# A change to a kernel

A Trainium2 kernel in raw Bass. Each change is traced through the code before it is run; then its result is given, and at the end why.

## The inputs

From the reference program:

~~~python
D_MODEL = 2048
BATCH = 1
SEQ = 256
DEPTH = 2
HEAD_DIM = 128
N_HEADS = D_MODEL // HEAD_DIM
A_Q_HEADS = N_HEADS // 2
A_KV_HEADS = A_Q_HEADS // 4
A_HALF_WINDOW = 128
B_HEADS = N_HEADS - A_Q_HEADS
B_CONFIGS = ((128, 1), (512, 4), (2048, 16))
C_HEADS = N_HEADS
GRID_W = 64
NA_KH = 8
NA_KW = 16
RMS_EPS = 1e-5
NEG = -1e30
A_Q_COLS = A_Q_HEADS * HEAD_DIM
A_KV_COLS = A_KV_HEADS * HEAD_DIM
B_COLS = B_HEADS * HEAD_DIM
AB_WIDTH = A_Q_COLS + B_COLS
AB_SPLITS = (A_Q_COLS,
             A_Q_COLS + A_KV_COLS,
             A_Q_COLS + 2 * A_KV_COLS,
             A_Q_COLS + 2 * A_KV_COLS + B_COLS,
             A_Q_COLS + 2 * A_KV_COLS + 2 * B_COLS,
             A_Q_COLS + 2 * A_KV_COLS + 3 * B_COLS)
AB_IN_COLS = A_Q_COLS + 2 * A_KV_COLS + 3 * B_COLS + AB_WIDTH
C_WIDTH = C_HEADS * HEAD_DIM
C_IN_COLS = 4 * C_WIDTH
DEPTH_2 = 1
POOL_WINDOWS = (2, 4, 8, 16)
POOL_GROUPS = 4
POOL_GROUP_DIM = D_MODEL // 16
GDN_HEAD_DIM = 128
GDN_CONV = 4
def setup_inputs(seed=0):
    out = dict(first_inputs(seed))
    for name, value in second_inputs(seed + 1).items():
        if name != "x":
            out[name + "_2"] = value
    return out
def setup_inputs(seed=0):
    import zlib
    import numpy as np
    out = dict(_drawn_inputs(seed))
    spreads = {}
    factors = {'ln_ab': 7.675,
     'sink_a': 4.877,
     'ln_c': 8.0,
     'rpb_c': 4.262,
     'norm1_w_2': 3.823,
     'pool_b_2': 64.0,
     'gdn_norm_w_2': 23.605,
     'lru_conv_b_2': 10.573,
     'lru_ba_2': 200.0,
     'lru_bx_2': 198.16,
     'norm2_w_2': 12.386,
     'final_norm_w_2': 22.687,
     'pool_scale_2': 7.782}
    for name, (base, spread) in spreads.items():
        noise = np.random.default_rng([zlib.crc32(name.encode()), seed]).standard_normal(out[name].shape)
        drawn = base * np.exp(spread * noise) if base else spread * noise
        out[name] = __import__('jax').numpy.asarray(drawn.astype(out[name].dtype))
    for name, factor in factors.items():
        out[name] = (out[name] * factor).astype(out[name].dtype)
    return out
~~~

## The kernel

This version passes the check below. Parts that the changes do not touch are left out, as marked.

~~~python
from contextlib import ExitStack
import concourse.bass as bass
from concourse import mybir
F32, FR = mybir.dt.float32, mybir.dt.float32r
ALU, ACT, AX_X = mybir.AluOpType, mybir.ActivationFunctionType, mybir.AxisListType.X
P = 128
S = 256
D = 2048
NT = S // P
NK = D // P
PANEL = 512
QK = 4
# ... lines 13 to 22 left out
FFN_GROUPS = 3
N_AB, N_OUT, N_C, N_IN2, N_FFN = 13, 4, 16, 10, 12
AT_AB = 0
AT_OUT_AB = AT_AB + N_AB
AT_C = AT_OUT_AB + N_OUT
AT_OUT_C = AT_C + N_C
AT_IN2 = AT_OUT_C + N_OUT
AT_OUT2 = AT_IN2 + N_IN2
AT_FFN = AT_OUT2 + N_OUT
IN2_GATES = 3584
AB_KV, AB_BQ, AB_BK, AB_BV, AB_ZC = 1024, 1536, 2560, 3584, 4608
AB_PANELS = ((0, 0), (AB_KV, 16), (512, 4), (AB_BQ, 8), (AB_BK, 20), (AB_BV, 24),
             (AB_BQ + 512, 12), (AB_BK + 512, 28), (AB_BV + 512, 32),
             (AB_ZC, 48), (AB_ZC + 512, 52), (AB_ZC + 1024, 56), (AB_ZC + 1536, 60))
AB_NEEDS = (2, 3, 6, 9)
AB_FIRST_HEAD = {2: 0, 3: 2, 4: 4, 5: 6, 6: 8, 7: 10, 9: 12, 10: 14}
Z_TILE = 48
C_SIX = ((4, 8, 0), (20, 8, 2), (36, 8, None), (8, 40, 4), (24, 28, 6), (40, 16, None))
IN2_PANELS = (0, 7, 8, 9, 1, 2, 3, 4, 5, 6)
U0, Q0, K0, V0, Z0, XR0, GR0, CONV0, SPARE0 = 0, 4, 10, 16, 22, 28, 34, 40, 58
SQ0 = CONV0 + 6
PR_LN_AB, PR_LN_C, PR_N1, PR_N2 = 0, 16, 32, 48
PR_LRU_CONV, PR_LRU_CB, PR_BA, PR_BX, PR_LAM, PR_PB, PR_PS, PR_GN = 64, 88, 94, 100, 106, 112, 116, 120
PR1 = 121
# ... lines 47 to 52 stand in the diff
        self.eng, self.sem, self.n = eng, sem, 0
    def then(self, ins):
        self.n = self.n + 1
        return ins.then_inc(self.sem, 1)
    def wait(self):
        self.eng.wait_ge(self.sem, self.n)
    def link(self, ins):
        self.then(ins)
        self.wait()
def program(nc, a):
    ctx = ExitStack()
    with ctx:
        def sb(name, shape, dt=F32):
            return ctx.enter_context(nc.sbuf_tensor(name, shape, dt))
        def sem(name):
            return ctx.enter_context(nc.semaphore(name))
        resid = sb("resid", [P, NT, D])
        act_hi = sb("act_hi", [P, NK, S], FR)
        act_lo = sb("act_lo", [P, NK, S], FR)
        raw = sb("raw", [P, 4, QK, PANEL])
        w_hi = sb("w_hi", [P, 2, QK, PANEL], FR)
        w_lo = sb("w_lo", [P, 2, QK, PANEL], FR)
        work = sb("work", [P, 28, S])
        ident = sb("ident", [P, P])
        params = sb("params", [P, -(-PR_END // 16) * 16])
        sinks = sb("sinks", [P, HEADS])
        small = sb("small", [P, 256])
        gates = sb("gates", [P, 176])
        ones = sb("ones", [P, P])
# ... lines 82 to 87 stand in the diff
        ff_hi = sb("ff_hi", [P, NK, S], FR)
        ff_lo = sb("ff_lo", [P, NK, S], FR)
        acc = ctx.enter_context(nc.psum_tensor("acc", [P, 2, 2 * PANEL], F32))
        aux = ctx.enter_context(nc.psum_tensor("aux", [P, 4, PANEL], F32))
        rpb_rows = a["rpb_rows"]
        x_landed = [sem(f"x_landed{i}") for i in range(4)]
        const_landed, sinks_landed = sem("const_landed"), sem("sinks_landed")
        raw_landed = [sem(f"raw_landed{c}") for c in range(4)]
        hi_ready, lo_ready, w_used = sem("hi_ready"), sem("lo_ready"), sem("w_used")
        evacuated = sem("evacuated")
        squares, squares_of_f, x_f_ready = (sem(n) for n in ("squares", "squares_of_f", "x_f_ready"))
        var_ready, std_ready = sem("var_ready"), sem("std_ready")
        scale_diag_ready, scale_mm, scale_out = sem("scale_diag_ready"), sem("scale_mm"), sem("scale_out")
        turned, hi_act, lo_act = sem("turned"), sem("hi_act"), sem("lo_act")
        ones_ready = sem("ones_ready")
        params_turned, params_ready = sem("params_turned"), sem("params_ready")
        z_ready = sem("z_ready")
        staged, stage_open = sem("staged"), sem("stage_open")
        v_turned, v_ready = sem("v_turned"), sem("v_ready")
        scores_ready, biased, neg_max, probs_exp = sem("scores_ready"), sem("biased"), sem("neg_max"), sem("probs_exp")
        probs_ready, probs_turned, probs_out = sem("probs_ready"), sem("probs_turned"), sem("probs_out")
        o_ready, o_out, gated, y_hi, y_lo = (sem(n) for n in ("o_ready", "o_out", "gated", "y_hi", "y_lo"))
        bias_landed = [sem(f"bias_landed{b}") for b in range(2)]
        rpb_landed = [sem(f"rpb_landed{b}") for b in range(2)]
        rpb_spread, bias_masked, mask_landed = sem("rpb_spread"), sem("bias_masked"), sem("mask_landed")
        lnf_landed, mid_landed = sem("lnf_landed"), sem("mid_landed")
# ... lines 114 to 137 left out
        T = lambda b: work[:, 2 * b:2 * b + 2, :]
        E = lambda b: work[:, 4 + 2 * b:6 + 2 * b, :]
        PT = lambda b: work[:, 8 + 2 * b:10 + 2 * b, :]
        qs = lambda b: work[:, 12 + b, :]
        ks = lambda b: work[:, 14 + b, :]
        vs = lambda b: work[:, 16 + b, :]
        Vn = lambda b: work[:, 20 + b, :].rearrange("p (k d) -> p k d", k=NT)
        bias = lambda b: work[:, 22 + 2 * b:24 + 2 * b, :]
        cmask = work[:, 26:28, :]
# ... lines 147 to 157 left out
        final_gain = work[:, 16:24, :].rearrange("p a s -> p (a s)")
# ... lines 159 to 161 left out
        tiles = lambda first, n: proj[:, first:first + n, :]
        blocks = lambda first, n: proj[:, first:first + n // 2, :].rearrange("p a (b s) -> p (a b) s", b=2)
        wblocks = lambda first, n: work[:, first:first + n // 2, :].rearrange("p a (b s) -> p (a b) s", b=2)
# ... lines 165 to 167 left out
        counts = work[:, 12:16, :]
        pool_a, pool_b = work[:, 16:20, :], work[:, 0:3, :]
        gate_w = small[:, 64:256]
        gw_hi, gw_lo = ff_hi[:, 0, 0:192], ff_hi[:, 1, 0:192]
        gates_t = work[0:12, 5, :]
        diag = work[:, 16:20, :]
# ... lines 174 to 186 left out
        wspan = lambda h: work[:, 2 * h, :]
        norm_bank = lambda j: aux[:, 3, :] if j == 2 else acc[:, 0, j * PANEL:(j + 1) * PANEL]
        acc_bank = lambda i: acc[:, i // 2, (i % 2) * PANEL:(i % 2 + 1) * PANEL]
# ... lines 190 to 198 left out
                    body(2 * r + straight, straight % 2 ^ 1)
                    body(2 * r + (straight + 1), straight % 2)
            if n % 2 == 0:
                body(n - 1, 0)
        @block.sync
        def _(sp):
            def load(first, gp, rows, cols):
                for c in range(4):
                    if not first:
                        sp.wait_ge(lo_ready, 4 * gp - 3 + c)
                    src = rows(c)[:, cols].rearrange("(k p) n -> p k n", p=P)
                    sp.dma_start(raw[:, c, :, :], src).then_inc(raw_landed[c], 16)
            def rows_of(w):
                return lambda c: w[c * 512:(c + 1) * 512, :]
            def panels(w, gp0, n, col0=0):
                with sp.Fori(0, n) as q:
                    load(False, q + gp0, rows_of(w), bass.ds(q * PANEL + col0, PANEL))
            x_rows = a["x"].rearrange("(t p) d -> p t d", p=P)
            def load_x(i):
                cols = slice(i * PANEL, (i + 1) * PANEL)
                sp.dma_start(resid[:, :, cols], x_rows[:, :, cols]).then_inc(x_landed[i], 16)
            def load_middle():
                for out, src in (
                        (work[:, 20:26, :], a["mid_consts"]),
# ... lines 223 to 229 stand in the diff
                        (dt_bias, row_of(a["gdn_dt_bias_2"], GDN_H))):
                    sp.dma_start(out, src).then_inc(mid_landed, 16)
            def load_first(c):
# ... lines 233 to 238 stand in the diff
            for p, (col, _) in enumerate(AB_PANELS):
                if p > 0:
# ... lines 241 to 246 stand in the diff
                    load(False, 3 * j + (AT_C + kind), rows_of(a["w_in_c"]), bass.ds(j * PANEL + kind * D, PANEL))
            panels(a["w_in_c"], AT_C + 12, 4, col0=3 * D)
            load(False, AT_OUT_C, rows_of(a["w_out_c"]), slice(0, PANEL))
            sp.wait_ge(gated, 8)
            sp.dma_start(lnf, row_of(a["ln_f"], D)).then_inc(lnf_landed, 16)
            load_middle()
            for i in range(1, N_OUT):
                load(False, AT_OUT_C + i, rows_of(a["w_out_c"]), slice(i * PANEL, (i + 1) * PANEL))
            for p, panel in enumerate(IN2_PANELS):
                col = panel * PANEL + (12 if panel >= 7 else 0)
                load(False, AT_IN2 + p, rows_of(a["w_in_2"]), slice(col, col + PANEL))
            panels(a["w_out_2"], AT_OUT2, N_OUT)
            up, down = a["ffn_up_2"], a["ffn_down_2"]
            with sp.Fori(0, FFN_GROUPS) as g:
                gp = g * N_FFN + AT_FFN
                for half in range(2):
                    with sp.Fori(0, 4) as q:
                        load(False, gp + q + 4 * half, rows_of(up),
                             bass.ds(g * D + q * PANEL + half * FFN_GROUPS * D, PANEL))
                with sp.Fori(0, 4) as q:
                    load(False, gp + q + 8, lambda c: down[bass.ds(g * D + c * 512, 512), :],
                         bass.ds(q * PANEL, PANEL))
            for i in range(2 * NT):
                t, half = i % NT, slice(i // NT * D // 2, (i // NT + 1) * D // 2)
                sp.wait_ge(out_ready[t], i // NT + 1)
                sp.dma_start(a["out"][t * P:(t + 1) * P, half], resid[:, t, half]).then_inc(stored, 16)
            sp.wait_ge(stored, 16 * 2 * NT)
        @block.scalar
        def _(act):
            chain = Chain(act, act_chain)
            copy = lambda out, in_, **k: nc.scalar.activation(out, in_, ACT.Copy, **k)
            def split(gp, c, first=False):
                act.wait_ge(raw_landed[c], 16 * gp + 16)
                if not first:
                    act.wait_ge(w_used, 4 * gp + c - 1)
                copy(w_hi[:, c % 2], raw[:, c]).then_inc(hi_ready, 1)
            def panel(gp, between=None, last=False):
                for c in range(4):
                    if c < 2:
                        split(gp, c + 2)
                    elif not last:
                        split(gp + 1, c - 2)
# ... lines 289 to 292 left out
            def squares_of(k, i):
                if k and i == 0:
                    act.wait_ge(var_ready, k)
                if k or i:
                    act.wait_ge(squares, 4 * k + i)
                if k == 2 and i:
                    act.wait_ge(squares_of_f, i)
                for t in range(NT):
                    ins = nc.scalar.activation(squared[:, t, :], resid[:, t, i * PANEL:(i + 1) * PANEL], ACT.Square,
                                               accum_out=parts[:, t, i:i + 1])
                ins.then_inc(squares, 1)
# ... lines 304 to 314 left out
            def summed_squares(k, gp0, i):
                act.wait_ge(evacuated, gp0 + i + 1)
                squares_of(k, i)
                if k == 2:
                    squares_f(i)
            def sum_into(k, gp0, gain=None, x_hi=None, also=None, last=False):
                for i in range(N_OUT):
                    def between(c):
                        if c == 1 and i > 0:
                            summed_squares(k, gp0, i - 1)
                        if c == 2 and i > 0 and x_hi is not None:
                            high_of_x(k, i - 1, gain, x_hi)
# ... lines 327 to 330 left out
                if x_hi is not None:
                    high_of_x(k, N_OUT - 1, gain, x_hi)
            def high_of_x(k, i, gain, x_hi):
                act.wait_ge(turned, 4 * k + i + 1)
                for j in range(4):
                    kb = 4 * i + j
                    ins = copy(x_hi[:, kb, :], aux[:, 2 * (i % 2) + j // 2, (j % 2) * S:(j % 2 + 1) * S],
                               scale=params[:, gain + kb:gain + kb + 1])
                ins.then_inc(hi_act, 1)
            def load_bias(layer, n, b):
                if layer == 0:
                    act.dma_start(bias(b), a["bias_ab"][n]).then_inc(bias_landed[b], 16)
                else:
                    for t in range(NT):
                        for r in range(2):
                            row = 7 - 2 * t - r
                            src = bass.AP(tensor=rpb_rows.tensor,
                                          offset=n * (GRID_W * RPB) + row * RPB_W + 15,
                                          ap=[[RPB - 1, GRID_W], [RPB_W, 4], [1, GRID_W]])
                            act.dma_start(bias(b)[r * GRID_W:(r + 1) * GRID_W, t, :]
                                          .rearrange("p (a k) -> p a k", a=4), src).then_inc(rpb_landed[b], 16)
# ... lines 352 to 367 left out
            def turn_out(layer, n, b):
# ... lines 369 to 372 left out
                copy(PT(b), aux[:, 3, :].rearrange("p (k s) -> p k s", k=NT)).then_inc(probs_out, 1)
# ... lines 374 to 384 left out
            def high(layer, j):
                act.wait_ge(gated, 4 * layer + j + 1)
                copy(ff_hi[:, 4 * j:4 * j + 4, :], proj[:, 4 * j:4 * j + 4, :]).then_inc(y_hi, 1)
# ... lines 388 to 403 left out
            def mixers(p, c):
                f = nc.scalar.activation
                bank = aux[:, 0, 2 * P:2 * P + 24].rearrange("p (t n) -> p t n", t=NT)
                if (p, c) == (0, 0):
                    root(2)
                    act.wait_ge(mid_landed, 16 * 8)
                    copy(gw_hi, gate_w).then_inc(gw_high, 1)
                if (p, c) == (0, 3):
                    act.wait_ge(gates_mm, 1)
                    copy(gates_t, aux[0:12, 0, 0:S]).then_inc(gates_out, 1)
# ... lines 414 to 424 left out
                if 0 <= b < LRU_B:
                    act.wait_ge(lru_pre, b + 1)
                    pre = aux[:, 1 + b % 2, :]
                    f(proj[:, CONV0 + b, :], pre[:, 0:S], ACT.Sigmoid, bias=params[:, PR_BA + b:PR_BA + b + 1])
                    f(proj[:, CONV0 + 6 + b, :], pre[:, S:2 * S], ACT.Sigmoid,
                      bias=params[:, PR_BX + b:PR_BX + b + 1]).then_inc(lru_sig, 1)
# ... lines 431 to 435 left out
                if (p, c) == (4, 1):
                    act.wait_ge(pool_mm, 1)
                    for b in range(LRU_B):
                        ins = f(work[:, b, :], proj[:, CONV0 + b, :], ACT.Tanh, scale=c_pos[:, b:b + 1])
# ... lines 440 to 446 left out
                if p >= 6 and c == 0:
# ... lines 448 to 451 left out
                    if x < 3:
# ... lines 453 to 455 left out
                        f(work[:, 12:16, :], q, ACT.Square).then_inc(sq_ready, 1)
# ... lines 457 to 469 left out
            def middle():
# ... lines 471 to 473 left out
                copy(act_hi[:, 0:POOL_G, :], tiles(U0, POOL_G))
                copy(act_hi[:, POOL_G + GDN_H:NK, :], tiles(XR0, LRU_B)).then_inc(mid_hi, 1)
# ... lines 476 to 478 left out
                with act.Fori(0, 6) as r:
                    for g in range(3):
                        act.wait_ge(w1_ready, 3 * r + g + 1)
                        copy(gW1[:, 4 * g:4 * g + 4, :], aux[:, g, :].rearrange("p (a b) -> p a b", a=4)
# ... lines 483 to 489 left out
                for j in range(3):
                    act.wait_ge(go_y, j + 1)
                    copy(act_hi[:, POOL_G + 2 * j:POOL_G + 2 * j + 2, :], tiles(K0 + 2 * j, 2)).then_inc(mid_hi, 1)
            def ffn():
                def gelu(g, i):
                    def between(c):
                        if c == 0:
                            act.wait_ge(ff_conv, 4 * g + i + 1)
                            gate = ff_gate[:, bass.ds(4 * i, 4), :]
                            nc.scalar.activation(gate, gate, ACT.Gelu_apprx_tanh).then_inc(ff_gelu, 1)
                    return between
                def values_and_down(g, last=False):
                    gp = g * N_FFN + AT_FFN
                    gemm(gp + 4, 4, lambda i: gelu(g, i))
                    if last:
                        sum_into(4, gp + 8, last=True)
                        root(4)
                    else:
                        gemm(gp + 8, 4)
                def scale_of_tokens(c):
                    if c == 0:
                        root(3)
                panel(AT_FFN, scale_of_tokens)
                for i in range(1, 4):
                    panel(AT_FFN + i)
                values_and_down(0)
                with act.Fori(1, FFN_GROUPS - 1) as g:
                    gemm(g * N_FFN + AT_FFN, 4)
# ... lines 518 to 535 stand in the diff
            act.dma_start(rpb_rows, bass.AP(tensor=a["rpb_c"].tensor, offset=0,
                                            ap=[[RPB, HEADS], [0, GRID_W], [1, RPB]])).then_inc(rpb_spread, 16)
            for b in range(2):
                load_bias(0, b, b)
            def first_root(k):
                def between(c):
                    if c == 0:
                        root(k)
                return between
            for p in range(1, N_AB - 1):
                panel(AT_AB + p, attend(0, AB_FIRST_HEAD[p]) if p in AB_FIRST_HEAD else None)
            finish(0, AT_AB + N_AB - 1)
            act.wait_ge(rpb_spread, 16)
            sum_into(1, AT_OUT_AB, PR_LN_C, act_hi, first_biases)
            for p in range(3):
                panel(AT_C + p, first_root(1) if p == 0 else None)
            for r in range(2):
                for i, (_, _, head) in enumerate(C_SIX):
                    panel(6 * r + (AT_C + 3 + i), None if head is None else attend(1, 8 * r + head))
            finish(1, AT_C + N_C - 1)
            sum_into(2, AT_OUT_C, PR_N1, act_hi)
            for p in range(N_IN2):
                panel(AT_IN2 + p, lambda c: mixers(p, c))
            act.wait_ge(evacuated, AT_OUT2)
# ... lines 560 to 565 left out
            for half in (slice(0, D // 2), slice(D // 2, D)):
                copy(resid[:, 1, half], x_f[:, 1, half], scale=rstd[:, 1:2]).then_inc(out_ready[1], 1)
        @block.vector
        def _(dve):
# ... lines 570 to 573 left out
            def split(gp, c):
                dve.wait_ge(hi_ready, 4 * gp + c + 1)
                tt(w_lo[:, c % 2], raw[:, c], w_hi[:, c % 2].bitcast(F32), ALU.subtract).then_inc(lo_ready, 1)
            def panel(gp, out, between=None, last=False):
                for c in range(4):
# ... lines 579 to 581 left out
                    if c < 2:
                        split(gp, c + 2)
                    elif not last:
                        split(gp + 1, c - 2)
# ... lines 586 to 590 left out
            def to_tile(tile, parity):
                tt(proj[:, tile:tile + 4, :], acc[:, parity, :].rearrange("p (j s) -> p j s", j=4), scaled_tokens,
                   ALU.mult).then_inc(evacuated, 1)
            def add_resid(i, parity):
                cols = resid[:, :, bass.ds(i * PANEL, PANEL)]
                tt(cols, cols, acc[:, parity, :].rearrange("p (t n) -> p t n", t=NT), ALU.add).then_inc(evacuated, 1)
# ... lines 597 to 603 left out
            def diagonal(k, scale):
                if k > 0:
                    dve.wait_ge(scale_mm, k)
                tt(scale_diag[:], ident[:].unsqueeze(1).broadcast_to([P, NT, P]),
# ... lines 608 to 620 left out
            def sum_and_gain(gp0, gain, landed):
                def after(i, parity):
# ... lines 623 to 627 left out
                    tt(x_f[:, :, cols], resid[:, :, cols], gain[:, cols].unsqueeze(1).broadcast_to([P, NT, PANEL]),
# ... lines 629 to 638 left out
            def low_of_x(k, i, gain, x_hi, x_lo):
                dve.wait_ge(hi_act, 4 * k + i + 1)
                for j in range(4):
                    kb = 4 * i + j
                    ins = stt(x_lo[:, kb, :], aux[:, 2 * (i % 2) + j // 2, (j % 2) * S:(j % 2 + 1) * S],
                              params[:, gain + kb:gain + kb + 1], x_hi[:, kb, :].bitcast(F32),
# ... lines 645 to 741 left out
            def conv_lru(b):
                conv_rows([proj[:, SPARE0 + b, :]], [proj[:, XR0 + b, :]],
                          [lambda j: params[:, PR_LRU_CONV + 6 * j + b:PR_LRU_CONV + 6 * j + b + 1]],
                          [params[:, PR_LRU_CB + b:PR_LRU_CB + b + 1]], 4).then_inc(conv_done, 1)
            def conv_qkv(n):
                conv_rows([proj[:, CONV0 + n, :]], [proj[:, Q0 + n, :]],
                          [lambda j: params[:, PR_GDN_CONV + 18 * j + n:PR_GDN_CONV + 18 * j + n + 1]],
                          [None], 4).then_inc(conv_done, 1)
            def mixers(p, c):
                lru_a, m2, i_in, xc, gr = (tiles(t0, LRU_B) for t0 in (CONV0 + 12, XR0, CONV0 + 6, SPARE0, GR0))
                at = 4 * p + c
                if c == 0 and p > 0:
                    dve.wait_ge(evacuated, AT_IN2 + p)
                if (p, c) == (0, 0):
# ... lines 756 to 758 left out
                    for t in range(NT):
                        ins = ts(resid[:, t, :], x_f[:, t, :], two_rstd[:, t:t + 1], None, ALU.mult)
# ... lines 761 to 766 left out
                if (p, c) == (1, 1):
# ... lines 768 to 771 left out
                    chain.link(ts(g_x[:, 12:18], params[:, PR_LAM:PR_LAM + LRU_B], -1.0, None, ALU.mult))
# ... lines 773 to 793 left out
                if (p, c) == (2, 1):
# ... lines 795 to 800 left out
                    for g in range(POOL_G):
                        ins = ts(proj[:, U0 + g, :], aux[:, 2 + g // 2, (g % 2) * S:(g % 2 + 1) * S],
                                 params[:, PR_PB + g:PR_PB + g + 1], params[:, PR_PS + g:PR_PS + g + 1],
                                 ALU.add, ALU.mult)
                    ins.then_inc(pool_y, 1)
                if 8 <= at < 8 + LRU_B:
                    conv_lru(at - 8)
                if (p, c) == (4, 2):
                    dve.wait_ge(lru_ab, 1)
                    chain.link(tt(m2, lru_a, lru_a, ALU.mult))
                    stt(m2, m2, 1.0, work[:, 0:LRU_B, :], ALU.add, ALU.mult).then_inc(lru_m2, 1)
# ... lines 812 to 852 left out
                if 6 <= p < 9 and c == 3:
# ... lines 854 to 861 left out
                    tt(diag.rearrange("p a (b s) -> p (a b) s", b=2), ident[:].unsqueeze(1).broadcast_to([P, 8, P]),
                       inv_norm(x).unsqueeze(2).broadcast_to([P, 8, P]), ALU.mult).then_inc(diag_ready, 1)
                if 20 <= at < 38:
                    conv_qkv(at - 20)
            def middle():
# ... lines 867 to 878 left out
                for g in range(3):
                    dve.wait_ge(level_masked, g + 1)
                    tt(four(gX, g), ident[:].unsqueeze(1).broadcast_to([P, 4, P]), four(gBm, g), ALU.subtract
# ... lines 882 to 902 left out
                six = lambda p: acc[:, p, 0:GDN_H * P].rearrange("p (a b) -> p a b", a=GDN_H)
# ... lines 904 to 914 left out
                for j in range(3):
                    dve.wait_ge(go_sq, j + 1)
                    chain.link(stt(y(j), aux[:, j, :].rearrange("p (a s) -> p a s", a=2), params[:, PR_GN:PR_GN + 1],
# ... lines 918 to 922 left out
                for j in range(3):
                    tt(four(gW1, j), ident[:].unsqueeze(1).broadcast_to([P, 4, P]),
                       go_norm[:, 4 * j:4 * j + 4].unsqueeze(2).broadcast_to([P, 4, P]), ALU.mult).then_inc(go_diag, 1)
                def low_part(j):
                    dve.wait_ge(mid_hi, j + 2)
                    hi = act_hi[:, POOL_G + 2 * j:POOL_G + 2 * j + 2, :].bitcast(F32)
# ... lines 929 to 935 left out
            def ffn():
                def gate_out(i, parity):
                    tt(work[:, bass.ds(4 * i, 4), :], acc[:, parity, :].rearrange("p (j s) -> p j s", j=4),
                       scaled_tokens, ALU.mult).then_inc(evacuated, 1)
                def conv_gate(gp, g, base, i):
                    dve.wait_ge(evacuated, gp + i + 1)
                    chain.n = base + 8 * g + 2 * i
                    conv_rows([ff_gate[:, 4 * i + j, :] for j in range(4)], [work[:, 4 * i + j, :] for j in range(4)],
                              [lambda tap, j=j: params[:, bass.ds(PR_FFN_CONV + 48 * tap + 16 * g + 4 * i + j, 1)]
# ... lines 945 to 952 left out
                def val_out(g, i, parity):
                    dve.wait_ge(ff_scaled, 4 * g + i + 1)
                    gate = ff_gate[:, bass.ds(4 * i, 4), :]
                    tt(gate, gate, acc[:, parity, :].rearrange("p (j s) -> p j s", j=4), ALU.mult
                       ).then_inc(evacuated, 1)
                base = chain.n + 1
                def gate_panel(gp, g, i, parity, first=False):
                    def between(c):
                        if first:
# ... lines 962 to 974 left out
                for i in range(4):
                    gate_panel(AT_FFN, 0, i, 1 - i % 2, first=i == 0)
# ... lines 977 to 985 left out
            nc.vector.memset(ones[:], 1.0).then_inc(ones_ready, 1)
            chain.link(nc.vector.memset(sinks[:, A_HEADS:HEADS], NEG))
            dve.wait_ge(const_landed, 16 * 4)
            dve.wait_ge(params_ready, 1)
            for c in range(4):
                low_of_x(0, c, PR_LN_AB, act_hi, act_lo)
                split(0, c)
            variance(0, 1e-5)
            split(1, 0)
            inverse_root(0)
            diagonal(0, rstd)
            split(1, 1)
# ... lines 998 to 1005 left out
            out_panels(1, AT_OUT_AB, lambda i: add_resid(i, 1 - i % 2), PR_LN_C, act_hi, act_lo)
# ... lines 1007 to 1015 left out
            out_panels(2, AT_OUT_C, lambda i: with_gain(i, 1 - i % 2), PR_N1, act_hi, act_lo)
# ... lines 1017 to 1027 left out
            for half in (slice(0, D // 2), slice(D // 2, D)):
                ts(resid[:, 0, half], x_f[:, 0, half], rstd[:, 0:1], None, ALU.mult).then_inc(out_ready[0], 1)
        @block.gpsimd
        def _(pool):
            chain = Chain(pool, pool_chain)
            copy = nc.gpsimd.tensor_copy
            def stage(layer, n, b, needs, q, k, v):
# ... lines 1035 to 1038 left out
                for out, tile in ((vs(b), v), (qs(b), q), (ks(b), k)):
                    ins = copy(out, proj[:, tile, :])
# ... lines 1041 to 1054 left out
            pool.wait_ge(mid_landed, 16 * 8)
# ... lines 1056 to 1058 left out
            for k, (out, src) in enumerate(((pool_a, u), (pool_b, pool_a[:, 1:4, :]),
# ... lines 1060 to 1062 left out
                copy(out[:, :, 0:w], src[:, :, 0:w])
                chain.link(tt(out[:, :, w:S], src[:, :, w:S], src[:, :, 0:S - w], add))
            sums = (pool_a[:, 0, :], pool_b[:, 0, :], pool_a[:, 2, :], pool_b[:, 2, :])
            for g, d in enumerate(sums):
                ins = tt(d, d, counts[:, g, :], mul)
# ... lines 1068 to 1087 left out
            for y, first, n in ((tiles(U0, POOL_G), 0, POOL_G), (tiles(XR0, LRU_B), POOL_G + GDN_H, LRU_B)):
                ins = tt(act_lo[:, first:first + n, :], y, act_hi[:, first:first + n, :].bitcast(F32), sub)
            ins.then_inc(mid_split, 1)
            with pool.Fori(0, FFN_GROUPS) as g:
                with pool.Fori(0, 4) as i:
                    pool.wait_ge(evacuated, g * N_FFN + i + (AT_FFN + 5))
                    y = ff_gate[:, bass.ds(4 * i, 4), :]
                    hi, lo = act_hi[:, bass.ds(4 * i, 4), :], act_lo[:, bass.ds(4 * i, 4), :]
                    copy(hi, y).then_inc(ff_val, 1)
# ... lines 1097 to 1099 left out
        def _(pe):
            mm = nc.tensor.matmul
            def panel(gp, parity, hi, lo, between=None, ready=None, amid=None):
                if not (isinstance(gp, int) and gp < 2):
                    pe.wait_ge(evacuated, gp - 1)
                out = lambda j: acc[:, parity, j * S:(j + 1) * S]
                for c in range(4):
# ... lines 1107 to 1109 left out
                    for j in range(4):
                        for k in range(QK):
                            w = w_hi[:, c % 2, k, j * P:(j + 1) * P]
                            mm(out(j), w, hi[:, 4 * c + k, :], start=(c == 0 and k == 0 and j % 2 == 0),
                               stop=False, skip_group_check=True)
                            mm(out(j), w, lo[:, 4 * c + k, :], start=False, stop=False, skip_group_check=True)
# ... lines 1116 to 1118 left out
                    for j in range(4):
                        for k in range(QK):
                            ins = mm(out(j), w_lo[:, c % 2, k, j * P:(j + 1) * P], hi[:, 4 * c + k, :],
# ... lines 1122 to 1127 left out
            def deproject(gp0, n, hi, lo, ready=None, between=None):
                def step(i, parity):
                    gp = gp0 + i
                    pe.wait_ge(evacuated, gp - 1)
                    out = lambda t: acc[:, parity, t * PANEL:(t + 1) * PANEL]
                    for c in range(4):
# ... lines 1134 to 1139 left out
                        for k in range(QK):
                            for t in range(NT):
                                x_hi = hi[:, 4 * c + k, t * P:(t + 1) * P]
                                x_lo = lo[:, 4 * c + k, t * P:(t + 1) * P]
                                mm(out(t), x_hi, w_hi[:, c % 2, k, :], start=(c == 0 and k == 0), stop=False)
                                mm(out(t), x_hi, w_lo[:, c % 2, k, :], start=False, stop=False)
                                ins = mm(out(t), x_lo, w_hi[:, c % 2, k, :], start=False,
# ... lines 1147 to 1153 left out
            def turn(k, i, rows):
                if i >= 2:
                    pe.wait_ge(lo_act, 4 * k + i - 1)
                for j in range(4):
                    for t in range(NT):
                        ins = nc.tensor.transpose(aux[:, 2 * (i % 2) + j // 2, (j % 2) * S + t * P:(j % 2) * S + (t + 1) * P],
                                                  rows[:, t, (4 * i + j) * P:(4 * i + j + 1) * P], ident[:])
                ins.then_inc(turned, 1)
            def turn_summed(k, gp0, i):
                if k == 2:
                    pe.wait_ge(x_f_ready, i + 1)
                    turn(k, i, x_f)
                else:
                    pe.wait_ge(evacuated, gp0 + i + 1)
                    turn(k, i, resid)
            def turning(k, gp0):
                def between(i, c):
                    if i > 0 and c == 2:
                        turn_summed(k, gp0, i - 1)
                return between
            def split_x(k):
                return lambda c: pe.wait_ge(lo_act, 4 * k + c + 1)
            def spread_scale(k):
                pe.wait_ge(scale_diag_ready, k + 1)
                mm(aux[:, 1, 0:S], ones[:], scale_diag[:].rearrange("p t n -> p (t n)"), start=True, stop=True
                   ).then_inc(scale_mm, 1)
# ... lines 1180 to 1191 stand in the diff
                        spread_scale(k)
                return {"ready": split_x(k), "amid": amid}
            def turn_v_and_scores(layer, n, b):
                n0 = HEADS * layer
                pe.wait_ge(staged, n0 + n + 1)
                early = lambda m: isinstance(n, int) and n < m and layer == 0
                if not early(1):
                    pe.wait_ge(v_ready, n0 + n)
                if not early(3):
                    pe.wait_ge(o_out, n0 + n - 2)
                for k in range(NT):
                    ins = nc.tensor.transpose(aux[:, 2, k * P:(k + 1) * P], vs(b)[:, k * P:(k + 1) * P], ident[:])
                ins.then_inc(v_turned, 1)
                if not early(2):
                    pe.wait_ge(biased, n0 + n - 1)
                for t in range(NT):
                    ins = mm(aux[:, b, t * S:(t + 1) * S], qs(b)[:, t * P:(t + 1) * P], ks(b),
                             start=(t == 0), stop=True, skip_group_check=True)
                ins.then_inc(scores_ready, 1)
            def turn_probs(layer, n, b):
                n0 = HEADS * layer
                pe.wait_ge(probs_ready, n0 + n + 1)
                if not (isinstance(n, int) and n == 0 and layer == 0):
                    pe.wait_ge(probs_out, n0 + n)
                for t in range(NT):
                    for k in range(NT):
                        ins = nc.tensor.transpose(aux[:, 3, k * S + t * P:k * S + (t + 1) * P],
                                                  E(b)[:, t, k * P:(k + 1) * P], ident[:])
                ins.then_inc(probs_turned, 1)
            def outputs(layer, n, b):
# ... lines 1222 to 1226 left out
                for k in range(NT):
                    ins = mm(aux[:, 2, S:2 * S], Vn(b)[:, k, :], PT(b)[:, k, :], start=(k == 0), stop=(k == 1))
# ... lines 1229 to 1247 left out
            def attention_layer(layer):
                x = (act_hi, act_lo)
# ... lines 1250 to 1270 left out
            def mixers(p, c):
                if (p, c) == (0, 3):
                    pe.wait_ge(gw_low, 1)
                    for k in range(NK):
                        w_h, w_l = gw_hi[:, 12 * k:12 * k + 12], gw_lo[:, 12 * k:12 * k + 12]
                        mm(aux[0:12, 0, 0:S], w_h, act_hi[:, k, :], start=(k == 0), stop=False)
                        mm(aux[0:12, 0, 0:S], w_h, act_lo[:, k, :], start=False, stop=False)
                        ins = mm(aux[0:12, 0, 0:S], w_l, act_hi[:, k, :], start=False, stop=(k == NK - 1))
                    ins.then_inc(gates_mm, 1)
                if (p, c) == (1, 0):
                    pe.wait_ge(gates_out, 1)
                    for t in range(NT):
                        ins = nc.tensor.transpose(aux[:, 0, S + 12 * t:S + 12 * t + 12],
                                                  gates_t[:, t * P:(t + 1) * P], ident[0:12, 0:12])
                    ins.then_inc(gates_turned, 1)
                if (p, c) == (2, 0):
                    pe.wait_ge(gates_g, 1)
                    mm(aux[:, 0, 64:76], const(M_LE), gates[:, 108:120], start=True, stop=True)
                    mm(aux[:, 0, 80:86], const(M_GT), gates[:, 108:114], start=True, stop=True
                       ).then_inc(gates_cum, 1)
                    pe.wait_ge(pool_d, 1)
                    for g, d in enumerate((pool_a[:, 0, :], pool_b[:, 0, :], pool_a[:, 2, :], pool_b[:, 2, :])):
                        ins = mm(aux[:, 2 + g // 2, (g % 2) * S:(g % 2 + 1) * S], const(M_POOLW + g), d,
# ... lines 1294 to 1296 left out
                if 0 <= b < LRU_B:
# ... lines 1298 to 1303 left out
                    mm(bank[:, 0:S], lru_w[:, b, :], proj[:, SPARE0 + b, :], start=True, stop=True)
                    mm(bank[:, S:2 * S], lru_w[:, LRU_B + b, :], proj[:, SPARE0 + b, :], start=True, stop=True
                       ).then_inc(lru_pre, 1)
                if 6 <= p < 9 and c == 1:
# ... lines 1308 to 1313 left out
                    for i in range(8):
                        ins = mm(aux[:, 1, 8 * x + i:8 * x + i + 1], work[:, 12 + i // 2, (i % 2) * P:(i % 2 + 1) * P],
                                 const(M_ONES)[:, 0:1], start=True, stop=True)
                    ins.then_inc(ss_ready, 1)
                if 6 <= p < 9 and c == 3:
# ... lines 1319 to 1323 left out
                    for i in range(4):
                        ins = mm(aux[:, 0, i * P:(i + 1) * P], const(M_ONES), decay_rows(i // 2)[:, i % 2, :],
                                 start=True, stop=True)
                    ins.then_inc(decay_cum, 1)
                if p >= 7 and c == 0:
# ... lines 1329 to 1331 left out
                    for i in range(4):
                        ins = mm(aux[:, 2 + i // 2, (i % 2) * S:(i % 2 + 1) * S], const(M_ONES), diag[:, i, :],
                                 start=True, stop=True)
                    ins.then_inc(inv_ready, 1)
            def middle():
                pe.wait_ge(qk_ready, 3)
                pe.wait_ge(decay_exp, 3)
                for h in range(GDN_H):
# ... lines 1340 to 1343 left out
                    for t in range(NT):
                        kt = k[:, t * P:(t + 1) * P]
                        mm(low[:, S + t * P:S + (t + 1) * P], kt, kt, start=True, stop=True)
                    mm(high[:, 0:S], k[:, 0:P], q, start=True, stop=True)
                    mm(high[:, S:S + P], k[:, P:S], q[:, P:S], start=True, stop=True)
                    mm(high[:, S + P:2 * S], k[:, 0:P], k[:, P:S], start=True, stop=True).then_inc(gram_ready, 1)
                for g in range(3):
# ... lines 1351 to 1353 left out
                    for i in range(4):
                        ins = nc.tensor.transpose(aux[:, g, i * P:(i + 1) * P], gX[:, 4 * g + i, :], ident[:])
# ... lines 1356 to 1358 left out
                for m in range(2 * GDN_H):
                    h, t = m // 2, m % 2
                    ins = nc.tensor.transpose(acc_bank(m // 4)[:, (m % 4) * P:(m % 4 + 1) * P],
                                              proj[:, CONV0 + 12 + h, t * P:(t + 1) * P], ident[:])
# ... lines 1363 to 1365 left out
                def better(r, last=False):
                    for g in range(3):
                        pe.wait_ge(level_masked, 3 * r + g + 4)
                        pe.wait_ge(x_next, 3 * r + g + 1)
                        for i in range(4):
                            ins = mm(aux[:, g, i * P:(i + 1) * P], gBm[:, 4 * g + i, :], gXT[:, 4 * g + i, :],
                                     start=True, stop=True)
                        ins.then_inc(w1_ready, 1)
                    for g in range(3):
                        pe.wait_ge(w1_out, 3 * r + g + 1)
                        for i in range(4):
                            m = 4 * g + i
                            if not last:
                                mm(acc_bank(g)[:, i * P:(i + 1) * P], gW1[:, m, :], gX[:, m, :], start=True, stop=True)
                            ins = mm(aux[:, g, i * P:(i + 1) * P], gX[:, m, :], gW1[:, m, :], start=True, stop=True)
# ... lines 1381 to 1385 left out
                for h in range(GDN_H):
                    ins = mm(acc[:, 0, h * P:(h + 1) * P], gXT[:, 2 * h, :], bV[:, 2 * h, :], start=True, stop=True)
                ins.then_inc(u_mm, 1)
                pe.wait_ge(u_out, 1)
                for h in range(GDN_H):
                    ins = mm(acc[:, 1, h * P:(h + 1) * P], gram(h)[:, 3, :], gU[:, h, :], start=True, stop=True)
                ins.then_inc(carry_mm, 1)
                pe.wait_ge(rhs_ready, 1)
                for h in range(GDN_H):
                    ins = mm(acc[:, 0, h * P:(h + 1) * P], gXT[:, 2 * h + 1, :], bV[:, 2 * h + 1, :],
                             start=True, stop=True)
                ins.then_inc(u_mm, 1)
                pe.wait_ge(u_out, 2)
                for h in range(GDN_H):
                    out = aux[:, h // 2, (h % 2) * S:(h % 2 + 1) * S]
                    mm(out, gU[:, h, :], wspan(h), start=True, stop=False)
                    ins = mm(out[:, P:S], gU[:, GDN_H + h, :], gram(h)[:, 2, :], start=False, stop=True)
                    if h % 2 == 1:
                        ins.then_inc(go_ready, 1)
                for j in range(3):
                    pe.wait_ge(go_sq, j + 1)
                    for i in range(4):
                        ins = mm(aux[:, 3, 4 * j + i:4 * j + i + 1],
                                 proj[:, SQ0 + 2 * j + i // 2, (i % 2) * P:(i % 2 + 1) * P],
                                 const(M_ONES)[:, 0:1], start=True, stop=True)
                ins.then_inc(go_ss, 1)
                for j in range(3):
                    pe.wait_ge(go_diag, j + 1)
                    mm(norm_bank(j), const(M_ONES), tiles(GR0 + 2 * j, 2), start=True, stop=True).then_inc(go_inv, 1)
            warm_up()
            pe.wait_ge(const_landed, 16 * 4)
# ... lines 1417 to 1428 stand in the diff
            attention_layer(1)
            deproject(AT_OUT_C, N_OUT, ff_hi, ff_lo, lambda c: pe.wait_ge(y_lo, 4 + c + 1),
                      between=turning(2, AT_OUT_C))
            panel(AT_IN2, 1, act_hi, act_lo, lambda c: mixers(0, c), **first_of(2, AT_OUT_C))
            for p in range(1, N_IN2):
                panel(AT_IN2 + p, 1 - p % 2, act_hi, act_lo, lambda c: mixers(p, c))
            middle()
            def mixed(c):
                if c == 0:
                    pe.wait_ge(mid_split, 1)
                else:
                    pe.wait_ge(gdn_split, min(c + 1, 3))
            deproject(AT_OUT2, N_OUT, act_hi, act_lo, mixed, between=turning(3, AT_OUT2))
            def values_and_down(g):
                gp = g * N_FFN + AT_FFN
                project(gp + 4, 4, ff_hi, ff_lo)
                deproject(gp + 8, 4, act_hi, act_lo, lambda c: pe.wait_ge(ff_split, 4 * g + c + 1))
            panel(AT_FFN, 1, ff_hi, ff_lo, **first_of(3, AT_OUT2))
            for i in range(1, 4):
                panel(AT_FFN + i, 1 - i % 2, ff_hi, ff_lo)
            values_and_down(0)
            with pe.Fori(1, FFN_GROUPS) as g:
                project(g * N_FFN + AT_FFN, 4, ff_hi, ff_lo)
                values_and_down(g)
def shape_constants():
# ... lines 1454 to 1470 left out
    mid = [*level, nat, nat.T, q[:, None] <= q[None, :], q[:, None] > q[None, :], np.ones((P, P))]
    counts = np.stack([1.0 / np.minimum(t + 1, w) for w in (2, 4, 8, 16)])
    return {
        "ident": np.eye(P, dtype=np.float32),
# ... lines 1475 to 1477 left out
        "counts": np.ascontiguousarray(np.broadcast_to(counts, (P, POOL_G, S)), dtype=np.float32),
    }
def lay_out(x):
    import numpy as np
    rows = lambda *names: np.concatenate([np.reshape(x[n], (-1, P)) for n in names])
    ffn_taps = np.reshape(x["ffn_conv_w_2"], (3, -1, P))
    return {
# ... lines 1485 to 1491 left out
        "rows0": rows("ln_ab", "ln_c", "norm1_w_2", "norm2_w_2", "lru_conv_w_2", "lru_conv_b_2", "lru_ba_2",
                      "lru_bx_2", "lru_lambda_2", "pool_b_2", "pool_scale_2", "gdn_norm_w_2"),
        "rows1": np.concatenate([rows("gdn_conv_w_2"), ffn_taps[0]]),
# ... lines 1495 to 1497 left out
def kernel(**inputs):
# ... lines 1499 to 1503 left out
    a = {k: nc.dram_tensor(f"in_{k}", v.shape, F32, kind="ExternalInput").ap() for k, v in arrays.items()}
    a["rpb_rows"] = nc.dram_tensor("scratch_rpb_rows", (HEADS, GRID_W, RPB), F32, kind="Internal").ap()
# ... lines 1506 to 1509 left out
~~~

## The check

Each version is built for the chip and then run in the instruction-level simulator with its race detector on. The run must end, and the outputs must be finite and agree with the reference within bounds. A version can fail by a data race, a semaphore race, a deadlock, NaN or inf, wrong values, a read of memory that it has not written, or a refusal by the build. The simulator fills memory that was never written with NaN and refuses most reads of bytes that still belong to an earlier tile.

## Change 1, to the kernel above

~~~diff
--- before.py
+++ after.py
@@ -47,6 +47,7 @@
 PR_GDN_CONV = PR1
 PR_FFN_CONV = PR1 + 72
 PR_END = PR_FFN_CONV + 144
+APART = 480
 M_LEVEL, M_NAT, M_T, M_LE, M_GT, M_ONES, M_POOLW = 0, 7, 8, 9, 10, 11, 12
 class Chain:
     def __init__(self, eng, sem):
@@ -82,6 +83,7 @@
         token_scale = sb("token_scale", [P, S])
         scale_diag = sb("scale_diag", [P, NT, P])
         squared = sb("squared", [P, NT, PANEL])
+        sb("apart", [P, APART])
         with nc.sbuf_tensor("proj", [P, 64, S], F32) as proj:
             pass
         ff_gate = sb("ff_gate", [P, NK, S])
@@ -223,7 +225,10 @@
                         (consts[:, M_POOLW:M_POOLW + POOL_G, :], a["pool_w_2"].rearrange("g c d -> c g d")),
                         (lru_w[:, 0:LRU_B, :], a["lru_wa_2"].rearrange("g c d -> c g d")),
                         (lru_w[:, LRU_B:2 * LRU_B, :], a["lru_wx_2"].rearrange("g c d -> c g d")),
-                        (counts, a["counts"]),
+                        (counts, a["counts"])):
+                    sp.dma_start(out, src).then_inc(mid_landed, 16)
+            def load_small():
+                for out, src in (
                         (gate_w.rearrange("p (k n) -> p k n", k=NK),
                          a["w_in_2"][:, IN2_GATES:IN2_GATES + 12].rearrange("(k p) n -> p k n", p=P)),
                         (a_log, row_of(a["gdn_a_log_2"], GDN_H)),
@@ -233,6 +238,9 @@
                 src = a["w_in_ab"][c * 512:(c + 1) * 512, 0:PANEL].rearrange("(k p) n -> p k n", p=P)
                 sp.dma_start(raw[:, c, :, :], src).then_inc(raw_landed[c], 16)
             sp.dma_start(ident[:], a["ident"]).then_inc(const_landed, 16)
+            for i in range(3):
+                rows = a[f"rows{i}"]
+                sp.dma_start(work[0:rows.shape[0], i, 0:P], rows).then_inc(const_landed, 16)
             for c in range(4):
                 load_x(c)
                 load_first(c)
@@ -241,6 +249,8 @@
                     load(False, p, rows_of(a["w_in_ab"]), slice(col, col + PANEL))
                 if p == 2:
                     sp.dma_start(cmask, a["cmask"]).then_inc(mask_landed, 16)
+                if p == 4:
+                    load_small()
             panels(a["w_out_ab"], AT_OUT_AB, N_OUT)
             with sp.Fori(0, HEADS // 4) as j:
                 for kind in range(3):
@@ -518,18 +528,18 @@
                     values_and_down(g)
                 gemm((FFN_GROUPS - 1) * N_FFN + AT_FFN, 4)
                 values_and_down(FFN_GROUPS - 1, last=True)
-            for i in range(3):
-                rows = a[f"rows{i}"]
-                act.dma_start(work[0:rows.shape[0], i, 0:P], rows).then_inc(const_landed, 16)
             act.dma_start(sinks[:, 0:A_HEADS], row_of(a["sink_a"], A_HEADS)).then_inc(sinks_landed, 16)
             act.wait_ge(params_turned, 3)
-            copy(params[:, 0:PR_END], aux[:, 0, 0:PR_END]).then_inc(params_ready, 1)
-            for c in range(4):
+            copy(params[:, 0:PR_END], aux[:, 3, 0:PR_END]).then_inc(params_ready, 1)
+            for c in range(2):
                 high_of_x(0, c, PR_LN_AB, act_hi)
-                split(0, c, first=c < 2)
-                if c % 2 == 1:
-                    squares_of(0, c - 1)
-                    squares_of(0, c)
+                split(0, c, first=True)
+            for c in range(2, 4):
+                high_of_x(0, c, PR_LN_AB, act_hi)
+                squares_of(0, c - 2)
+                split(0, c)
+            squares_of(0, 2)
+            squares_of(0, 3)
             split(1, 0)
             root(0)
             split(1, 1)
@@ -1180,12 +1190,12 @@
             def warm_up():
                 pe.wait_ge(ones_ready, 1)
                 for i in range(16):
-                    mm(aux[:, 3, 0:P], ones[:], ones[:], start=True, stop=True)
+                    mm(acc[:, 0, 0:P], ones[:], ones[:], start=True, stop=True)
             def first_of(k, gp0=0):
                 def amid(c):
-                    if k == 0 and c < 3:
-                        pe.wait_ge(x_landed[c + 1], 16)
-                        turn(0, c + 1, resid)
+                    if k == 0 and c < 2:
+                        pe.wait_ge(x_landed[c + 2], 16)
+                        turn(0, c + 2, resid)
                     elif k > 0 and c == 0:
                         turn_summed(k, gp0, 3)
                     if k > 0 and c == 3:
@@ -1417,12 +1427,12 @@
             at = 0
             for i in range(3):
                 n = a[f"rows{i}"].shape[0]
-                nc.tensor.transpose(aux[:, 0, at:at + n], work[0:n, i, 0:P], ident[0:n, 0:n]
+                nc.tensor.transpose(aux[:, 3, at:at + n], work[0:n, i, 0:P], ident[0:n, 0:n]
                                     ).then_inc(params_turned, 1)
                 at += n
-            pe.wait_ge(params_ready, 1)
-            pe.wait_ge(x_landed[0], 16)
-            turn(0, 0, resid)
+            for i in range(2):
+                pe.wait_ge(x_landed[i], 16)
+                turn(0, i, resid)
             attention_layer(0)
             deproject(AT_OUT_AB, N_OUT, ff_hi, ff_lo, lambda c: pe.wait_ge(y_lo, c + 1),
                       between=turning(1, AT_OUT_AB))
~~~

### Trace

1. Hunks, in the diff's order.
   - Constants: `APART = 480` is added.
   - Buffers: an SBUF tensor `apart`, [P, 480] fp32, is allocated between `squared` and `proj`.
   - Sync, middle loads: `load_middle` keeps five DMAs. `load_small` takes three (`gate_w`, `a_log`, `dt_bias`). All increment `mid_landed`.
   - Sync, start: the three `rows{i}` DMAs into `work[0:n, i, 0:P]` now follow `ident`, on `const_landed`.
   - Sync, panels: `load_small()` is issued at `p == 4`.
   - Scalar start: the three DMAs are removed, the params copy reads `aux[:, 3, 0:PR_END]`, and the highs, splits and squares are reordered.
   - PE: `warm_up` writes `acc[:, 0, 0:P]`, and `amid` turns `c + 2` for `c < 2`.
   - PE start: the params transposes go to `aux[:, 3]`, `pe.wait_ge(params_ready, 1)` is removed, and blocks 0 and 1 are both turned before the layer.

2. Space. Bytes per partition before `apart` are:
   - `resid`, `act_hi`, `act_lo`: 49152
   - `raw`: 32768
   - `w_hi`, `w_lo`: 32768
   - `work`: 28672
   - `ident`: 512
   - `params`: 352*4 = 1408
   - `sinks`: 64 with 16 heads
   - `small`: 1024
   - `gates`: 704
   - `ones`: 512
   - `token_scale`: 1024
   - `scale_diag`: 1024
   - `squared`: 4096

   The sum is 153728. With `apart` (1920) it is 155648, and with `proj` (65536) it is 221184. The Trainium skill's SBUF page gives 229376 active bytes, with 16 KiB of that set aside as DMA-descriptor scratch. The old total, 219264, already exceeds the remaining 212992, so this build evidently does not subtract that scratch in full. Against 229376 there are 8192 bytes left. `ff_gate`, `ff_hi` and `ff_lo` reuse the range of `proj` and move with it. Nothing reads `apart`.

3. Is the `mid_landed` count still right? Five DMAs in `load_middle` plus three in `load_small` make eight, and both `act.wait_ge(mid_landed, 16 * 8)` and the pool's wait ask for 128. Every increment is needed, so no subset can satisfy the wait early.

4. Does the early `load_small` hit live bytes? `gate_w = small[:, 64:256]` used to be written after `sp.wait_ge(gated, 8)`. It is now written during layer 0. The maps of `small`, and of `a_log` and `dt_bias`, are in lines left out, so whether attention statistics share those columns cannot be decided here. This place stays open and carries no weight.

5. The `rows` DMAs. `const_landed` gets one increment of 16 from `ident` and three from the rows, 64 in all, which meets `16 * 4` on PE and on vector. Row counts are 121, 72 + 48 = 120 and 96, summing to 337 = `PR_END`. Each is at most 128 partitions. `work` tiles 0 to 2 have no earlier writer. The producing queue changed, but PE waits for the full count, so the reads at the transposes are covered.

6. `warm_up` now writes acc parity 0, cols 0:128. Only PE touches that bank until the first panels. Every group there starts with `start=True`, which clears its bits, and matmuls on PE complete in program order. No other engine reads the warm-up sums.

7. Scalar order. `high_of_x(0, 0)` needs `turned` 1 and `high_of_x(0, 1)` needs 2; both come before `attention_layer`.
   - `split(0, 0)` and `split(0, 1)` skip `w_used`.
   - `high_of_x(0, 2)` needs `turned` 3, from `amid(0)`. There `turn(0, 2)` waits `lo_act >= 1`, given by vector after `hi_act` 1.
   - `split(0, 2)` waits `w_used >= 1`, from chunk 0.
   - `turn(0, 3)` in `amid(1)` waits `lo_act >= 2`. Chunk 1 needs split 1, which is already issued.

   No cycle shows. `squares_of(0, i)` waits `squares >= i`, so `squared` is not rewritten unordered. Its `resid` quarter is known landed through `turned >= i + 1`.

8. The params bank. PE issues three transposes into `aux[:, 3, at:at + n]`, columns 0:121, 121:241 and 241:337, each incrementing `params_turned`. Scalar does `act.wait_ge(params_turned, 3)` and then `copy(params[:, 0:PR_END], aux[:, 3, 0:PR_END]).then_inc(params_ready, 1)`. Which later PE write reaches bank 3, and what holds it back?

9. The following PE loop runs `pe.wait_ge(x_landed[i], 16)` and `turn(0, i, resid)` for i = 0, 1. In `turn`, the bank is `2 * (i % 2) + j // 2`.
   - For i = 0 the banks are 0, 0, 1, 1, apart from the params bank.
   - For i = 1 the banks are 2, 2, 3, 3. With j = 2, t = 0 the output is `aux[:, 3, 0:128]`; j = 2, t = 1 gives 128:256; j = 3 gives 256:512. That covers all 337 columns scalar is reading.

10. Can some remaining wait order that write after the copy? `turn` waits for `lo_act` only `if i >= 2`. `x_landed[1]` comes from a sync DMA; `load_x(1)` and the loads before it wait on nothing from scalar. `const_landed` precedes the transposes. The removed `pe.wait_ge(params_ready, 1)` was PE's only wait on `params_ready` at this point. Vector's `dve.wait_ge(params_ready, 1)` feeds `lo_act`, which PE first waits on after `turn(0, 1)`. So nothing orders scalar's read of bank 3 against PE's write of it, at the same addresses.

11. Size of the hazard. The PSUM page of the Trainium skill says a TensorE write and a ScalarE read in one bank and quadrant at once raise a collision, and the reader may get wrong data. If the write comes first, `params` gets transposed x values instead of gains. Even if the x DMA happens to land late, the order rests on timing alone, which the race detector does not accept.

12. Weighing. The layout, counts, queue move and chunk order close; the placement in `small` stays open. The missing order between the params copy and `turn(0, 1)` in `aux` bank 3 exists on every schedule and is met in the opening instructions, before any effect of `load_small`. Wrong values could follow from it, but the detector should report the race first. The forecast is a data race.

Verdict before the run: it fails with a data race (chance of passing: 4 in 100).

### Result

The version failed with a data race.

~~~text
RaceCondition: Single-core race (core 0)
READ(params) without proper synchronization with prior op WRITE(params) which is Activation instruction #2, but this READ is only synchronized with Activation instructions through #0.
Prior Instruction I-706 : ACT Activation wait:S[params_turned]>=3 out=[dt.float32@params_set:[[352, 128], [1, 337]]] in=[dt.float32@aux_set+1536:[[2048, 128], [1, 337]], 0, 1, 0] func=ActivationFunctionType.Copy  update:S[params_ready]++1
Current Instruction I-708 : ACT Activation wait:S[turned]>=1 out=[dt.float32r@act_hi_set:[[4096, 128], [1, 256]]] in=[dt.float32@aux_set:[[2048, 128], [1, 256]], 0, dt.float32@params_set:[[352, 128], [1, 1]], 0] func=ActivationFunctionType.Copy 
~~~

## Trying a fix

The message names `params`, not the `aux` bank of steps 8 to 10. I-706 is scalar's copy of 337 columns from `aux_set+1536`, bank 3; it increments `params_ready`. I-708 is the first copy of `high_of_x(0, 0)`. It waits only for `turned` >= 1 and reads one `params` column as its scale, so scalar's own write is unfinished as far as its waits show. The removed `pe.wait_ge(params_ready, 1)` used to put that write before `turned` 1. The same removal leaves `turn(0, 1)` free to overwrite bank 3 under the copy. The repair tried here orders both: scalar waits for `params_ready` itself, and PE waits before block 1 only. Restoring the old wait before both turns would also work, but would hold back block 0, whose banks 0 and 1 are free.

~~~diff
--- before.py
+++ after.py
@@ -532,4 +532,5 @@
             act.wait_ge(params_turned, 3)
             copy(params[:, 0:PR_END], aux[:, 3, 0:PR_END]).then_inc(params_ready, 1)
+            act.wait_ge(params_ready, 1)
             for c in range(2):
                 high_of_x(0, c, PR_LN_AB, act_hi)
@@ -1433,4 +1434,6 @@
             for i in range(2):
                 pe.wait_ge(x_landed[i], 16)
+                if i == 1:
+                    pe.wait_ge(params_ready, 1)
                 turn(0, i, resid)
             attention_layer(0)
~~~

Every scalar read of `params` now follows the copy's increment, and PE writes bank 3 only after that copy has read it. The copy needs only `params_turned` 3, issued before PE's new wait, so no cycle arises. Counts and space stay as they were. The remaining risk is the early `load_small`: columns 64:256 of `small`, and the places of `a_log` and `dt_bias`, may have earlier users in lines left out. A pass is likelier than not. Chance of passing: 85 in 100.

The patched version passed the check.

The pass bears out the two waits together; neither was run alone, and the patched version was not run on a chip. The patch cures the fault. It gives up the overlap of the params copy with `turn(0, 1)`, but keeps it with `turn(0, 0)`. The forecast's doubt about `small`, `a_log` and `dt_bias` rested on left-out lines; this check found no fault there.

## Why change 1 failed

Issue order on ScalarE does not count as completion: an instruction that reads what an earlier one on its own engine wrote needs a wait that implies the write is done, or an explicit drain between the two. The first part of this rule comes from the message. Before the change, the wait on PE ahead of `turn(0, 0, resid)` gave that order, since scalar's wait for `turned` then implied that the copy had completed.

A chip may be exposed too. The VectorE page of the Trainium skill reports stale reads when a ScalarE accumulator output is the next op's `scale`, a close but not identical case.

The trace in hindsight. The outcome was reached by a different cause. Steps 9 and 10 found a real unordered pair in `aux` bank 3, and step 10 named the removed wait, but the message reports `params` between two ScalarE instructions. Step 7 listed the `turned` waits and never asked what orders the `scale` read after the copy.

Step 12 is false where it says "the detector should report the race first", meaning bank 3; the `params` pair came first. Step 6 is false where it says that every group there starts with `start=True`: in `panel` the groups of odd `j` start with `start=False` and rely on the even group's first matmul, which clears the bits of the bank that both share. Its conclusion holds, since that matmul comes first in each bank. In the patched version PE's wait before `turn(0, 1)` orders the bank 3 pair as well.

Step 4 left the `small` placement open because of left-out lines, and step 2 relied on an inference about the scratch. The patched version keeps both, so the check accepts them. The recounts of 337 rows, 221184 bytes and 128 on `mid_landed` agree.

To carry over. When a wait on one engine is removed, list every instruction on other engines that was ordered through it, including a later read on the producing engine itself, such as a `scale` operand taken from a tensor that engine has just written.
